# A change to a kernel

A Trainium2 kernel in Tile for eight cores. Each change is traced through the code before it is run; then its result is given, and at the end why.

## The inputs

From the reference program:

~~~python
D_MODEL = 1024
BATCH = 1
SEQ = 1024
DEPTH = 1
DEC_BATCH = 1
DEC_SEQ = 2048
PAST_LEN = 128
MIX_WIDTH = 2 * D_MODEL
W_A = MIX_WIDTH // 2
W_B = MIX_WIDTH - W_A
CHUNK = 128
A_HEADS = 4
A_HEAD_DIM = W_A // A_HEADS
B_GROUP_CH = 16
B_GROUPS = W_B // B_GROUP_CH
B_STATE = 64
N_DIR = 2
PROJ_COLS = 3 * W_A + 2 * W_B
EPS = 1e-6
DT_MIN = 1e-3
DT_MAX = 1e-1
kernel_name = "hymba_gmlp_s5_bidir_encoder"
_drawn_inputs = setup_float32
def setup_float32(seed: int = 0) -> dict:
    key = jax.random.key(0)
    ks = jax.random.split(key, 24)
    f32 = jnp.float32
    x_prompt = jax.random.normal(ks[0], (BATCH, SEQ, D_MODEL), f32)
    x_sample = jax.random.normal(ks[1], (DEC_BATCH, DEC_SEQ, D_MODEL), f32)
    norm_g = 1.0 + 0.05 * jax.random.normal(ks[2], (DEPTH, D_MODEL), f32)
    w_in = jax.random.normal(ks[3], (DEPTH, D_MODEL, PROJ_COLS), f32) * D_MODEL ** -0.5
    ln_g = 1.0 + 0.05 * jax.random.normal(ks[4], (DEPTH, W_A), f32)
    ln_b = 0.02 * jax.random.normal(ks[5], (DEPTH, W_A), f32)
    w_s = jax.random.normal(ks[6], (DEPTH, A_HEADS, CHUNK, CHUNK), f32) * CHUNK ** -0.5
    b_s = 1.0 + 0.1 * jax.random.normal(ks[7], (DEPTH, A_HEADS, CHUNK), f32)
    shp = (DEPTH, N_DIR, B_GROUPS, B_STATE)
    lam_re = -0.5 + 0.01 * jax.random.normal(ks[8], shp, f32)
    lam_im = math.pi * jnp.arange(B_STATE, dtype=f32) + 0.01 * jax.random.normal(ks[9], shp, f32)
    log_dt = jax.random.uniform(ks[10], (DEPTH, N_DIR, B_GROUPS), f32,
                                math.log(DT_MIN), math.log(DT_MAX))
    bshp = (DEPTH, N_DIR, B_GROUPS, B_STATE, B_GROUP_CH)
    b_re = jax.random.normal(ks[11], bshp, f32) * (2 * B_GROUP_CH) ** -0.5
    b_im = jax.random.normal(ks[12], bshp, f32) * (2 * B_GROUP_CH) ** -0.5
    cshp = (DEPTH, N_DIR, B_GROUPS, B_GROUP_CH, B_STATE)
    c_re = jax.random.normal(ks[13], cshp, f32) * (2 * B_STATE) ** -0.5
    c_im = jax.random.normal(ks[14], cshp, f32) * (2 * B_STATE) ** -0.5
    d_skip = jax.random.normal(ks[15], (DEPTH, W_B), f32)
    w_glu = jax.random.normal(ks[16], (DEPTH, W_B, W_B), f32) * W_B ** -0.5
    b_glu = 0.02 * jax.random.normal(ks[17], (DEPTH, W_B), f32)
    w_out = jax.random.normal(ks[18], (DEPTH, MIX_WIDTH, D_MODEL), f32) * MIX_WIDTH ** -0.5
    final_g = 1.0 + 0.05 * jax.random.normal(ks[19], (D_MODEL,), f32)
    return {"x_prompt": x_prompt, "x_sample": x_sample, "norm_g": norm_g, "w_in": w_in,
            "ln_g": ln_g, "ln_b": ln_b, "w_s": w_s, "b_s": b_s,
            "lam_re": lam_re, "lam_im": lam_im, "log_dt": log_dt,
            "b_re": b_re, "b_im": b_im, "c_re": c_re, "c_im": c_im,
            "d_skip": d_skip, "w_glu": w_glu, "b_glu": b_glu, "w_out": w_out,
            "final_g": final_g}
def setup_float32(seed=0):
    import zlib
    import numpy as np
    out = dict(_drawn_inputs(seed))
    spreads = {}
    factors = {'ln_g': 4.592,
     'ln_b': 8.0,
     'lam_re': 64.0,
     'lam_im': 38.792,
     'log_dt': 39.864,
     'b_re': 55.056,
     'b_im': 55.0,
     'c_re': 55.032,
     'c_im': 55.112,
     'b_glu': 64.0,
     'b_s': 3.395,
     'w_glu': 2.717}
    for name, (base, spread) in spreads.items():
        noise = np.random.default_rng([zlib.crc32(name.encode()), seed]).standard_normal(out[name].shape)
        drawn = base * np.exp(spread * noise) if base else spread * noise
        out[name] = __import__('jax').numpy.asarray(drawn.astype(out[name].dtype))
    for name, factor in factors.items():
        out[name] = (out[name] * factor).astype(out[name].dtype)
    return out
def setup_inputs():
    return {k: jnp.asarray(v).astype(jnp.bfloat16) for k, v in setup_float32(0).items()}
~~~

## The kernel

This version passes the check below.

~~~python
import math
from concourse import bass, mybir
from concourse.masks import make_identity
from concourse.kernels.custom_comms.mesh import tile_mesh_einops_device
from concourse.kernels.custom_comms.operand import DstId, remote_transfer
from concourse.libnrt import PhysicalAddress, get_dma_mask_from_physical, logical_to_physical_core_id
BF = mybir.dt.bfloat16
F32 = mybir.dt.float32
ACT = mybir.ActivationFunctionType
ALU = mybir.AluOpType
AX = mybir.AxisListType
GROUPS = [list(range(8))]
ALL = ("core_a", "core_b", "hbm")
EPS = 1e-6
MAGIC = 12582912.0
def input_shard_spec():
    return {
        "x_prompt": (None, ALL, None),
        "x_sample": (None, ALL, None),
        "lam_re": (None, None, ALL, None),
        "lam_im": (None, None, ALL, None),
        "log_dt": (None, None, ALL),
        "b_re": (None, None, ALL, None, None),
        "b_im": (None, None, ALL, None, None),
        "c_re": (None, None, ALL, None, None),
        "c_im": (None, None, ALL, None, None),
        "d_skip": (None, ALL),
    }
def kernel(tc, ins, outs):
    ET = mybir.EngineType
    with tc.manual_schedule(engines={ET.PE, ET.Activation, ET.SP, ET.Pool, ET.DVE}):
        build(tc, ins, outs)
def build(tc, ins, outs):
    nc = tc.nc
    P = 128
    V, G, S = nc.vector, nc.gpsimd, nc.scalar
    from contextlib import ExitStack
    with ExitStack() as es:
        wp = es.enter_context(tc.sbuf_pool(name="w", bufs=1))
        sp = es.enter_context(tc.sbuf_pool(name="s", bufs=1))
        rot = es.enter_context(tc.sbuf_pool(name="rot", bufs=2))
        ps = es.enter_context(tc.psum_pool(name="ps", bufs=1))
        dr = es.enter_context(tc.tile_pool(name="dr", bufs=1, space=bass.MemoryType.DRAM))
        def st(shape, dt=BF, name=None):
            return sp.tile(shape, dt, name=name)
        def s8(name, w=8):
            return st([P, w], F32, name=name)
        def tt(o, a, b, op, e=V):
            e.tensor_tensor(o, a, b, op=op)
        def psum(tag, shape, dt=F32, bufs=1):
            return ps.tile(shape, dt, name=tag, tag=tag, bufs=bufs)
        w_in = ins["w_in"][0, :, :].rearrange("(k p) c -> p k c", p=P)
        def load_w(name, src, c0, tag, pieces=2, e=nc.sync):
            t = wp.tile([P, 8, 1024], BF, name=name, tag=tag)
            n = 1024 // pieces
            for i in range(pieces):
                e.dma_start(out=t[:, :, n * i : n * i + n], in_=src[:, :, c0 + n * i : c0 + n * i + n])
            return t
        x_sb = sp.tile([P, 3, 1024], BF, name="x_sb", tag="XS")
        S.dma_start(out=x_sb[:, 0, :], in_=ins["x_prompt"][0, :, :])
        w_x = wp.tile([P, 8, 1024], BF, name="w_x", tag="wA")
        vec = st([64, P], name="vec")
        vec2 = vec[32:48, :]
        cnat = st([P, 2, P], name="cnat")
        bnat = st([P, 2, 8, 16], name="bnat")
        wsn = sp.tile([P, 4, P], BF, name="wsn", tag="WSN")
        ldt = st([8, 2], name="ldt")
        fg_b = st([P, 1024], name="fg_b")
        nc.sync.dma_start(out=vec[0:8, :], in_=ins["norm_g"][0, :].rearrange("(k p) -> k p", p=P))
        nc.sync.dma_start(out=ldt[:], in_=ins["log_dt"][:, :, :].rearrange("o d (r g) -> (o d r) g", g=2))
        nc.sync.dma_start(out=x_sb[:, 1, :], in_=ins["x_sample"][0, 0:P, :])
        for k in range(2):
            nc.sync.dma_start(
                out=w_x[:, 4 * k : 4 * k + 4, 0:512], in_=w_in[:, 4 * k : 4 * k + 4, 3072:3584]
            )
            if k == 0:
                for i, n in enumerate(["lam_re", "lam_im"]):
                    nc.sync.dma_start(
                        out=vec[8 + 8 * i : 16 + 8 * i, :],
                        in_=ins[n][:, :, :, :].rearrange("o d (r g) p -> (o d r) (g p)", g=2),
                    )
        nc.sync.dma_start(out=x_sb[:, 2, :], in_=ins["x_sample"][0, P : 2 * P, :])
        nc.sync.dma_start(out=w_x[:, :, 512:1024], in_=w_in[:, :, 3584:4096])
        for i, n in enumerate(["b_re", "b_im"]):
            nc.sync.dma_start(
                out=bnat[:, i, :, :],
                in_=ins[n][:, :, :, :, :].rearrange("o d (r g) p c -> (g p) (o d r) c", g=2),
            )
        for i, n in enumerate(["c_re", "c_im"]):
            src = ins[n][:, :, :, :, :].rearrange("o d (r g) c p -> (o d r) c g p", g=2)
            for g in range(2):
                nc.sync.dma_start(out=cnat[:, i, 64 * g : 64 * g + 64], in_=src[:, :, g, :])
        w_z = load_w("w_z", w_in, 2048, "wB")
        w_v = wp.tile([P, 8, 1024], BF, name="w_v", tag="wC")
        ident = st([P, P], name="ident")
        make_identity(nc, ident[:])
        eps = st([P, 1], F32, name="eps")
        G.memset(eps[:], EPS)
        mhalf = st([P, 1], F32, name="mhalf")
        G.memset(mhalf[:], -0.5)
        kk = st([P, 8, 16], F32, name="kk")
        kidx = sp.tile([P, 256], F32, name="kidx", tag="KX")
        io = dict(channel_multiplier=0, allow_small_or_imprecise_dtypes=True)
        G.iota(kk[:, 0:4, 0:8], [[0, 4], [-1, 8]], base=7, **io)
        G.iota(kk[:, 4:8, 0:8], [[0, 4], [1, 8]], base=0, **io)
        G.iota(kk[:, 0:4, 8:16], [[0, 4], [1, 8]], base=1, **io)
        G.iota(kk[:, 4:8, 8:16], [[0, 4], [-1, 8]], base=8, **io)
        G.iota(kidx[:], [[1, 256]], base=0, **io)
        def rstd_of(dst, src, scale, bias, tag):
            t = rot.tile([P, 1], F32, name="rs_" + tag)
            V.tensor_scalar(t[:], src, scale, bias, op0=ALU.mult, op1=ALU.add)
            G.tensor_tensor(dst, t[:], mhalf[:], op=ALU.pow)
        hT = sp.tile([P, 8, 384], BF, name="hT", tag="T3")
        vt = st([P, 64], F32, name="vt")
        ng, lre, lim, ldT = vt[:, 0:8], vt[:, 8:16], vt[:, 16:24], vt[:, 56:64]
        bgl, dsk = vt[:, 32:40], vt[:, 40:41]
        def sq_x(j):
            ss = rot.tile([P, 1], F32, name="ss")
            junk = rot.tile([P, 1024], BF, name="junk", tag="ob", bufs=1)
            S.activation(junk[:], x_sb[:, j, :], ACT.Square, accum_out=ss[:])
            return ss
        def rs_x(ss):
            rs = rot.tile([P, 1], F32, name="rs")
            rstd_of(rs[:], ss[:], 1.0 / 1024, EPS, "x")
            return rs
        def nrm_x(j, rs):
            xn = rot.tile([P, 1024], BF, name="xn", tag="xn")
            V.tensor_scalar(xn[:], x_sb[:, j, :], rs[:], None, op0=ALU.mult)
            return xn
        def tr_x(j, xn):
            tp = psum("tp", [P, 8, P], BF) if j == 2 else psum("y", [P, 8, P], BF, bufs=2)
            for k in range(8):
                nc.tensor.transpose(tp[:, k, :], xn[:, k * P : (k + 1) * P], ident[:])
            return tp
        def ev_x(j, tp):
            n = 4 if j < 2 else 8
            m = 2 if j == 0 else n
            for k in range(0, n, m):
                V.tensor_tensor(
                    hT[:, k : k + m, j * P : (j + 1) * P], tp[:, k : k + m],
                    ng[:, k : k + m].unsqueeze(2).to_broadcast([P, m, P]), op=ALU.mult,
                )
            for k in range(n, 8):
                S.mul(hT[:, k, j * P : (j + 1) * P], tp[:, k], ng[:, k : k + 1])
        xb = sp.tile([P, 3, 1024], BF, name="xb", tag="T1")
        def x_b(i, j, mid=None):
            pt = psum("mm", [P, 512], bufs=3)
            for k in range(8):
                if k == 4 and mid:
                    mid()
                nc.tensor.matmul(
                    pt[:], hT[:, k, j * P : (j + 1) * P], w_x[:, k, 512 * i : 512 * i + 512],
                    start=k == 0, stop=k == 7,
                )
            return lambda: S.copy(xb[:, j, 512 * i : 512 * i + 512], pt[:])
        warm = psum("u", [P, P], F32, bufs=2)
        def warm_up(n):
            for i in range(n):
                nc.tensor.matmul(warm[:], ident[:], ident[:], start=True, stop=True)
        vps = psum("y", [P, 64], BF, bufs=2)
        warm_up(28)
        nc.tensor.transpose(vps[:, 0:8], vec[0:8, :], ident[0:8, 0:8])
        warm_up(16)
        ss0 = rot.tile([P, 2], F32, name="ss0")
        SQ = 640
        junk0 = rot.tile([P, 1024], BF, name="junk0", tag="xn")
        junk1 = rot.tile([P, 1024 - SQ], F32, name="junk1", tag="xn")
        S.activation(junk0[:, :SQ], x_sb[:, 0, :SQ], ACT.Square, accum_out=ss0[:, 0:1])
        V.tensor_tensor_reduce(
            junk1[:], x_sb[:, 0, SQ:], x_sb[:, 0, SQ:], 1.0 / 1024, EPS,
            op0=ALU.mult, op1=ALU.add, accum_out=ss0[:, 1:2],
        )
        ldx = st([8, P], name="ldx")
        V.tensor_copy(
            ldx[:].rearrange("x (g p) -> x g p", g=2), ldt[:].unsqueeze(2).to_broadcast([8, 2, 64])
        )
        V.tensor_copy(vt[:, 0:8], vps[:, 0:8])
        ms0 = rot.tile([P, 1], F32, name="ms0")
        V.scalar_tensor_tensor(ms0[:], ss0[:, 0:1], 1.0 / 1024, ss0[:, 1:2], op0=ALU.mult, op1=ALU.add)
        rs0 = rot.tile([P, 1], F32, name="rs0")
        G.tensor_tensor(rs0[:], ms0[:], mhalf[:], op=ALU.pow)
        ss1 = sq_x(1)
        mask16 = st([P, 16], F32, name="mask16")
        V.tensor_reduce(
            mask16[:], ident[:].rearrange("p (g c) -> p c g", c=16), axis=AX.X, op=ALU.add
        )
        xn0 = nrm_x(0, rs0)
        rs1 = rs_x(ss1)
        tpx = psum("tp", [P, 8, P], BF)
        for k in range(8):
            nc.tensor.transpose(tpx[:, k, :], xn0[:, k * P : (k + 1) * P], ident[:])
        nc.tensor.transpose(vps[:, 56:64], ldx[:], ident[0:8, 0:8])
        nc.tensor.transpose(vps[:, 0:24], vec[0:24, :], ident[0:24, 0:24])
        ev_x(0, tpx)
        V.tensor_copy(vt[:, 8:24], vps[:, 8:24])
        V.tensor_copy(vt[:, 56:64], vps[:, 56:64])
        xn1 = nrm_x(1, rs1)
        warm_up(4)
        dt_ = s8("dt_")
        S.activation(dt_[:], ldT, ACT.Exp)
        ss2_ = sq_x(2)
        tp1 = []
        pt00 = x_b(0, 0, lambda: tp1.append(tr_x(1, xn1)))
        bc = lambda a, n: a.unsqueeze(2).to_broadcast([P, 8, n])
        zr, ya, nf, fr_ = s8("zr"), s8("ya"), s8("nf"), s8("fr_")
        tt(zr[:], lre, dt_[:], ALU.mult)
        V.scalar_tensor_tensor(ya[:], lim, 1.0 / (2 * math.pi), dt_[:], op0=ALU.mult, op1=ALU.mult)
        V.tensor_scalar(nf[:], ya[:], MAGIC, None, op0=ALU.add)
        ev_x(1, tp1[0])
        rs2_ = rs_x(ss2_)
        V.scalar_tensor_tensor(fr_[:], nf[:], MAGIC, ya[:], op0=ALU.subtract, op1=ALU.subtract)
        V.tensor_scalar(fr_[:], fr_[:], -1.0, None, op0=ALU.mult)
        xn2 = nrm_x(2, rs2_)
        angk = st([P, 8, 17], F32, name="angk")
        magk = st([P, 8, 17], F32, name="magk")
        tt(magk[:, :, 0:16], kk[:], bc(zr[:], 16), ALU.mult)
        V.tensor_copy(magk[:, :, 16:17], zr[:].unsqueeze(2))
        rho, th = s8("rho"), s8("th")
        S.activation(th[:], zr[:], ACT.Tanh, scale=0.5)
        S.activation(rho[:], zr[:], ACT.Exp, scale=8.0)
        S.activation(magk[:], magk[:], ACT.Exp)
        dum = st([P, 1], F32, name="dum")
        S.activation(dum[:], mhalf[:], ACT.Silu)
        tt(angk[:, :, 0:16], kk[:], bc(fr_[:], 16), ALU.mult)
        V.tensor_copy(angk[:, :, 16:17], fr_[:].unsqueeze(2))
        pt00()
        n1k = st([P, 8, 17], F32, name="n1k")
        sk = st([P, 8, 17], F32, name="sk")
        ck = st([P, 8, 17], F32, name="ck")
        V.tensor_scalar(n1k[:], angk[:], MAGIC, None, op0=ALU.add)
        V.scalar_tensor_tensor(n1k[:], n1k[:], MAGIC, angk[:], op0=ALU.subtract, op1=ALU.subtract)
        x_b(0, 1)()
        tp2 = tr_x(2, xn2)
        ev_x(2, tp2)
        phi = s8("phi")
        V.tensor_scalar(phi[:], fr_[:], 8.0, None, op0=ALU.mult)
        V.tensor_scalar(nf[:], phi[:], MAGIC, None, op0=ALU.add)
        V.scalar_tensor_tensor(phi[:], nf[:], MAGIC, phi[:], op0=ALU.subtract, op1=ALU.subtract)
        V.tensor_scalar(phi[:, 0:4], phi[:, 0:4], -1.0, None, op0=ALU.mult)
        den, t8 = s8("den"), s8("t8")
        tt(den[:], lre, lre, ALU.mult)
        tt(t8[:], lim, lim, ALU.mult)
        tt(den[:], den[:], t8[:], ALU.add)
        V.reciprocal(den[:], den[:])
        S.activation(sk[:], n1k[:], ACT.Sin, scale=-6.2831845)
        S.activation(ck[:], n1k[:], ACT.Sin, scale=3.1415925)
        magic = st([P, 1], F32, name="magic")
        V.memset(magic[:], MAGIC)
        tabc = sp.tile([P, 8, 256], BF, name="tabc", tag="TC")
        tabs = sp.tile([P, 8, 256], BF, name="tabs", tag="TS")
        angt = sp.tile([P, 6, 256], F32, name="angt", tag="uT")
        angu = sp.tile([P, 2, 256], F32, name="angu", tag="yT0")
        angs = {d: angt[:, n] if n < 6 else angu[:, n - 6] for n, d in enumerate((0, 4, 1, 5, 2, 6, 3, 7))}
        rnd = {}
        def table_ang(d):
            S.mul(angs[d], kidx[:], phi[:, d : d + 1])
            rnd[d] = rot.tile([P, 256], F32, name="rnd", tag=("a1", "a2")[d // 4])
            S.activation(rnd[d][:], kidx[:], ACT.Identity, scale=phi[:, d : d + 1], bias=magic[:])
        def table_arg(d):
            V.scalar_tensor_tensor(angs[d], rnd[d][:], MAGIC, angs[d], op0=ALU.subtract, op1=ALU.subtract)
        def table_sin(d):
            S.activation(tabs[:, d, :], angs[d], ACT.Sin, scale=-6.2831845)
            S.activation(angs[d], angs[d], ACT.Sin, scale=3.1415925)
            S.activation(angs[d], angs[d], ACT.Square)
            if d % 4:
                table_cos(d, G)
        def table_cos(d, e):
            e.tensor_scalar(tabc[:, d, :], angs[d], -2.0, 1.0, op0=ALU.mult, op1=ALU.add)
        x_b(1, 0)()
        table_ang(0)
        cps = psum("y", [P, 2, P], BF, bufs=2)
        for i in range(2):
            nc.tensor.transpose(cps[:, i, :], cnat[:, i, :], ident[:])
        x_b(0, 2)()
        xall_p = dr.tile([1024, P], BF, name="xall_p")
        xall_s = dr.tile([2048, P], BF, name="xall_s")
        tile_mesh_einops_device(
            tc, xall_p[:], xb[:, 0, :], rearrange="R p (S c) -> S (R p) c", sizes={"S": 8},
            replica_groups=GROUPS, stream="xp",
        )
        table_ang(4)
        table_ang(1)
        xk = sp.tile([P, 3, 1024], BF, name="xk", tag="T2")
        tt(ck[:], ck[:], ck[:], ALU.mult)
        h2 = s8("h2")
        V.tensor_scalar(h2[:], ck[:, :, 16], 2.0, None, op0=ALU.mult)
        V.tensor_scalar(ck[:], ck[:], -2.0, 1.0, op0=ALU.mult, op1=ALU.add)
        pr = st([P, 8, 17], F32, name="pr")
        pi = st([P, 8, 17], F32, name="pi")
        tt(pr[:], magk[:], ck[:], ALU.mult)
        tt(pi[:], magk[:], sk[:], ALU.mult)
        npi = st([P, 8, 8], F32, name="npi")
        V.tensor_scalar(npi[:], pi[:, :, 8:16], -1.0, None, op0=ALU.mult)
        cT = st([P, 2, 8, 16], F32, name="cT")
        crn = st([P, 2, 8, 16], name="crn")
        V.tensor_copy(cT[:, 0].rearrange("p x c -> p (x c)"), cps[:, 0])
        V.tensor_scalar(cT[:, 1].rearrange("p x c -> p (x c)"), cps[:, 1], -1.0, None, op0=ALU.mult)
        V.tensor_copy(crn[:], cT[:])
        nr, ni, fr, fi = s8("nr"), pi[:, :, 16], s8("fr"), s8("fi")
        V.scalar_tensor_tensor(nr[:], magk[:, :, 16], 1.0, th[:], op0=ALU.add, op1=ALU.mult)
        tt(nr[:], nr[:], ck[:, :, 16], ALU.mult)
        tt(nr[:], nr[:], h2[:], ALU.subtract)
        tt(fr[:], nr[:], lre, ALU.mult)
        tt(t8[:], ni, lim, ALU.mult)
        tt(fr[:], fr[:], t8[:], ALU.add)
        tt(fr[:], fr[:], den[:], ALU.mult)
        tt(fi[:], ni, lre, ALU.mult)
        tt(t8[:], nr[:], lim, ALU.mult)
        tt(fi[:], fi[:], t8[:], ALU.subtract)
        tt(fi[:], fi[:], den[:], ALU.mult)
        bb = st([P, 2, 8, 16], F32, name="bb")
        tb = st([P, 8, 16], F32, name="tb")
        tt(bb[:, 0], bnat[:, 0], bc(fr[:], 16), ALU.mult)
        tt(tb[:], bnat[:, 1], bc(fi[:], 16), ALU.mult)
        tt(bb[:, 0], bb[:, 0], tb[:], ALU.subtract)
        tt(bb[:, 1], bnat[:, 1], bc(fr[:], 16), ALU.mult)
        tt(tb[:], bnat[:, 0], bc(fi[:], 16), ALU.mult)
        tt(bb[:, 1], bb[:, 1], tb[:], ALU.add)
        def outer(dst, a, b_, e, pair, halves, parts=(0, 1)):
            for h in halves:
                r = slice(4 * h, 4 * h + 4)
                ar_, ai_ = (t[:, r].unsqueeze(3).to_broadcast([P, 4, 8, 16]) for t in a)
                br_, bi_ = (b_[:, i, r].unsqueeze(2).to_broadcast([P, 4, 8, 16]) for i in range(2))
                for i in parts:
                    ta, tb2 = pair()
                    e.tensor_tensor(ta, ar_, (br_, bi_)[i], op=ALU.mult)
                    e.tensor_tensor(tb2, ai_, (bi_, br_)[i], op=ALU.mult)
                    e.tensor_tensor(dst[:, i, r], ta, tb2, op=(ALU.subtract, ALU.add)[i])
        win = sp.tile([P, 2, 8, 8, 16], BF, name="win", tag="W4")
        og = sp.tile([P, 2, 4, 8, 16], F32, name="og", tag="zbT")
        pair_v = lambda: [rot.tile([P, 4, 8, 16], F32, name="ov", tag="xr")[:] for _ in range(2)]
        pair_g = lambda: [og[:, 0], og[:, 1]]
        table_ang(5)
        table_arg(0)
        table_arg(4)
        wout = st([P, 2, 8, 8, 16], name="wout")
        outer(wout, (pr[:, :, 8:16], npi[:]), cT, G, pair_g, (0,))
        outer(win, (pr[:, :, 0:8], pi[:, :, 0:8]), bb, V, pair_v, (0, 1))
        bblk = st([P, 2, 8, 2, 16], name="bblk")
        x_b(1, 1)()
        table_ang(2)
        table_sin(0)
        x_b(1, 2)()
        table_ang(6)
        table_sin(4)
        for d in (1, 5):
            table_arg(d)
        def b_blk():
            G.memset(bblk[:], 0.0)
            for g in range(2):
                r = slice(64 * g, 64 * g + 64)
                G.tensor_copy(bblk[r, :, :, g, :], bb[r])
        tile_mesh_einops_device(
            tc, xall_s[:].rearrange("(r j p) c -> r j p c", r=8, j=2), xb[:, 1:3, :],
            rearrange="R p j (S c) -> S R j p c", sizes={"S": 8}, replica_groups=GROUPS, stream="xs",
        )
        nc.sync.dma_start(out=xk[:, 0, :], in_=xall_p[:].rearrange("(k s) c -> k (s c)", s=8))
        nc.sync.dma_start(out=w_v[:, :, 0:512], in_=w_in[:, :, 1024:1536])
        nc.sync.dma_start(out=xk[:, 1:3, :], in_=xall_s[:].rearrange("(t k s) c -> k t (s c)", t=2, s=8))
        w_zb = load_w("w_zb", w_in, 4096, "wA")
        nc.sync.dma_start(out=w_v[:, :, 512:1024], in_=w_in[:, :, 1536:2048])
        nc.sync.dma_start(out=vec2[8:9, :], in_=ins["d_skip"][:, :])
        nc.sync.dma_start(out=vec2[0:8, :], in_=ins["b_glu"][0, :].rearrange("(k p) -> k p", p=P))
        nc.sync.dma_start(out=wsn[:], in_=ins["w_s"][0, :, :, :].rearrange("h p q -> p h q"))
        lng_b = sp.tile([P, 1024], BF, name="lng_b", tag="W4")
        nc.sync.dma_start(out=lng_b[:], in_=ins["ln_g"][:, :].to_broadcast([P, 1024]))
        lnb2 = st([P, 1024], name="lnb2")
        rank2 = st([P, 4, P], name="rank2")
        G.memset(lnb2[:], 0.0)
        G.memset(lnb2[0:2, :], 1.0)
        G.memset(rank2[:], 0.0)
        nc.sync.dma_start(out=lnb2[0:1, :], in_=ins["ln_b"][:, :])
        nc.sync.dma_start(out=rank2[1:2], in_=ins["b_s"][:, :, :])
        nc.sync.dma_start(out=fg_b[:], in_=ins["final_g"][:].unsqueeze(0).to_broadcast([P, 1024]))
        PIECES = tuple((32 * m, 32, 256 * m) for m in range(4))
        for a, n, o in PIECES:
            w = 8 * n
            for g in range(P // n):
                nc.sync.dma_start(
                    out=x_sb[n * g : n * g + n, 2, o : o + w],
                    in_=ins["x_sample"][0, P + a : P + a + n, w * g : w * g + w],
                )
        fgh, pairs = {}, {}
        def load_pieces():
            t = sp.tile([P, 256], BF, name="fgh", tag="WSN")
            q = sp.tile([P, P], F32, name="pairs", tag="KX")
            fgh[32], pairs[32] = t, q[:]
            for g in range(4):
                nc.sync.dma_start(
                    out=t[32 * g : 32 * g + 32, :],
                    in_=ins["final_g"][256 * g : 256 * g + 256].unsqueeze(0).to_broadcast([32, 256]),
                )
            tt(q[:, 0:64], ident[:, 0:64], ident[:, 64:128], ALU.add, G)
            tt(q[:, 0:32], q[:, 0:32], q[:, 32:64], ALU.add, G)
            for g in range(1, 4):
                G.tensor_copy(q[:, 32 * g : 32 * g + 32], q[:, 0:32])
        ones = st([P, 1], name="ones")
        G.memset(ones[:], 1.0)
        def late_vec():
            vps2 = psum("y", [P, 32], BF, bufs=2)
            nc.tensor.transpose(vps2[:, 0:9], vec2[0:9, :], ident[32:41, 32:41])
            V.tensor_scalar(vt[:, 32:40], vps2[:, 0:8], 0.5, None, op0=ALU.mult)
            V.tensor_copy(vt[:, 40:41], vps2[:, 8:9])
        outer(wout, (pr[:, :, 8:16], npi[:]), cT, G, pair_g, (1,))
        hbt = sp.tile([P, 7296], BF, name="hbt", tag="HB")
        hb = hbt[:, 0:6272].rearrange("p (i d c) -> p i d c", i=2, d=8)
        G.memset(hb[:, :, 0:4, 1:2], 0.0)
        G.memset(hb[:, :, 0:4, 133:134], 0.0)
        G.memset(hb[:, :, 4:8, 130:131], 0.0)
        G.memset(hb[:, :, 4:8, 390:391], 0.0)
        winT = sp.tile([P, 2, 8, P], BF, name="winT", tag="winT")
        def win_T(i):
            wt = psum("y", [P, 8, P], BF, bufs=2)
            for d in range(8):
                nc.tensor.transpose(wt[:, d, :], win[:, i, d].rearrange("p s c -> p (s c)"), ident[:])
            S.copy(winT[:, i], wt[:])
        kdr = dr.tile([P, 240], BF, name="kdr")
        toep = hbt[:, 6272:7296].rearrange("p (g f) -> p g f", g=8)
        def lags():
            kps = psum("mm", [P, 240], bufs=3)
            for r in range(4):
                o = kps[32 * r : 32 * r + 32, :]
                lf = [bblk[:, i, r].rearrange("p g c -> p (g c)") for i in range(2)]
                lb = [bblk[:, i, 4 + r].rearrange("p g c -> p (g c)") for i in range(2)]
                first = True
                for i in range(2):
                    mm = [
                        (o[:, 0:112], lb[i], wout[:, i, 4 + r, 1:8, :].rearrange("p t c -> p (t c)")),
                        (o[:, 112:128], lb[i], crn[:, i, 4 + r, :]),
                        (o[:, 112:128], lf[i], crn[:, i, r, :]),
                        (o[:, 128:240], lf[i], wout[:, i, r, 0:7, :].rearrange("p t c -> p (t c)")),
                    ]
                    for n, (oo, l, rr) in enumerate(mm):
                        nc.tensor.matmul(
                            oo, l, rr, start=first, stop=i == 1 and n == 3,
                            skip_group_check=True, tile_position=(0, 32 * r),
                        )
                        first = False
            kall = st([P, 240], name="kall")
            V.tensor_copy(kall[:], kps[:])
            V.scalar_tensor_tensor(
                kall[:, 112:128], mask16[:], dsk, kps[:, 112:128], op0=ALU.mult, op1=ALU.add
            )
            nc.sync.dma_start(out=kdr[:], in_=kall[:])
            for s in range(8):
                nc.sync.dma_start(
                    out=toep[16 * s : 16 * s + 16, :, :],
                    in_=kdr[:, 16 * (7 - s) : 16 * (7 - s) + 128].rearrange("(g c) f -> c g f", c=16),
                )
        X8 = sp.tile([P, 8, 384], BF, name="X8", tag="X8")
        xgs = {}
        def x_g(t):
            xg = xgs[t] = rot.tile([P, 8, 8, 16], BF, name="xg", tag="xn")
            S.copy(xg[:], xk[:, t, :].rearrange("k (s g c) -> k g s c", s=8, c=16))
        def x_8(t):
            tp = psum("y", [P, 8, P], BF, bufs=2)
            xg = xgs[t]
            for g in range(8):
                nc.tensor.transpose(tp[:, g, :], xg[:, g].rearrange("k s c -> k (s c)"), ident[:])
            V.tensor_copy(X8[:, :, t * P : (t + 1) * P], tp[:])
        def scan(seq, r, before_h=None):
            k0, n, c0 = ((0, 128, 2), (128, 256, 134))[seq]
            ub = rot.tile([P, 2, 2, n], BF, name="ub", tag="ub", bufs=3)
            for d in range(2):
                dp = d * 4 + r
                up = psum("u", [P, 2, 256], bufs=2)
                for g in range(2):
                    for i in range(2):
                        nc.tensor.matmul(
                            up[64 * g : 64 * g + 64, i, 0:n],
                            winT[:, i, dp, 64 * g : 64 * g + 64],
                            X8[:, 2 * r + g, k0 : k0 + n],
                            start=i == 0, stop=i == 1, skip_group_check=True, tile_position=(0, 64 * g),
                        )
                S.copy(ub[:, :, d, :], up[:, :, 0:n])
            tc_, ts_ = (t[:].rearrange("p (d r) k -> p d r k", d=2)[:, :, r, 0:n] for t in (tabc, tabs))
            a1 = rot.tile([P, 2, n], BF, name="a1", tag="a1")
            a2 = rot.tile([P, 2, n], BF, name="a2", tag="a2")
            if seq == 0 and r == 0:
                table_cos(0, V)
                table_cos(4, V)
            gg = rot.tile([P, 2, 2, n], BF, name="up_", tag="up_")
            tt(a1[:], ub[:, 0], tc_, ALU.mult)
            tt(a2[:], ub[:, 1], ts_, ALU.mult)
            tt(gg[:, 0], a1[:], a2[:], ALU.add)
            tt(a1[:], ub[:, 1], tc_, ALU.mult)
            tt(a2[:], ub[:, 0], ts_, ALU.mult)
            tt(gg[:, 1], a1[:], a2[:], ALU.subtract)
            for i in range(2):
                for d in range(2):
                    dp = d * 4 + r
                    o = gg[:, i, d, :]
                    if d:
                        o = rev(o)
                    V.tensor_tensor_scan(
                        o, rho[:, dp : dp + 1].to_broadcast([P, n]), o, 0.0, op0=ALU.mult, op1=ALU.add
                    )
            if before_h:
                before_h()
            for i, op in ((0, ALU.subtract), (1, ALU.add)):
                b1 = rot.tile([P, 2, n], BF, name="b1", tag="b1")
                b2 = rot.tile([P, 2, n], BF, name="b2", tag="b2")
                tt(b1[:], gg[:, i], tc_, ALU.mult)
                tt(b2[:], gg[:, 1 - i], ts_, ALU.mult)
                hv = hb[:, i].rearrange("p (d r) k -> p d r k", d=2)[:, :, r, :]
                tt(hv[:, :, c0 : c0 + n], b1[:], b2[:], op, G)
        yks, yTs = {}, {}
        def y_out(t):
            yp = [psum("u" if t == 2 else "y", [P, 4, P], bufs=2) for _ in range(2)]
            for g in range(8):
                nc.tensor.matmul(
                    yp[g % 2][:, g // 2, :], X8[:, g, t * P : (t + 1) * P], toep[:, g, :],
                    start=g < 2, stop=False, skip_group_check=True,
                )
            c0 = 2 if t == 0 else 134 + (t - 1) * P
            for r in range(4):
                for d in range(2):
                    cc = c0 - 1 if d == 0 else c0 + 1
                    for i in range(2):
                        for g in range(2):
                            rows = slice(64 * g, 64 * g + 64)
                            nc.tensor.matmul(
                                yp[g][:, r, :], hb[rows, i, d * 4 + r, cc : cc + P],
                                wout[rows, i, d * 4 + r].rearrange("p t c -> p (t c)"),
                                start=False, stop=r == 3 and d == 1 and i == 1, skip_group_check=True,
                                tile_position=(64 * g, 0),
                            )
            yk = yks[t] = rot.tile([P, 8, P], BF, name="yk", tag="yk")
            yv = yk[:].rearrange("k t (r g c) -> k r g t c", g=2, c=16)
            for g in range(2):
                S.activation(
                    yv[:, :, g], yp[g][:].rearrange("k r (t c) -> k r t c", c=16), ACT.Gelu_apprx_tanh
                )
        def y_T(t):
            if t == 0:
                yTs[0] = sp.tile([P, 1, 1024], BF, name="yT0", tag="yT0")
            if t == 1:
                yTs[1] = sp.tile([P, 2, 1024], BF, name="yT1", tag="TC")
            yT = yTs[min(t, 1)]
            tp = psum("y", [P, 8, P], BF, bufs=2) if t == 2 else psum("tp", [P, 8, P], BF)
            for s in range(8):
                nc.tensor.transpose(tp[:, s, :], yks[t][:, s, :], ident[:])
            S.mul(yT[:, max(t - 1, 0), :].rearrange("c (k s) -> c k s", s=8), tp[:].rearrange("c s k -> c k s"), 0.5)
        gyall = sp.tile([P, 3072], BF, name="gyall", tag="T2")
        gyp = gyall[:, 0:1024].rearrange("p (s f) -> p s f", s=8)
        gys = gyall[:, 1024:3072].rearrange("p (s f) -> p s f", s=8)
        def send_y(seq):
            src = yTs[seq][:].rearrange("c t f -> c (t f)")
            tile_mesh_einops_device(
                tc, (gyp, gys)[seq][:], src.rearrange("c (s f) -> c s f", s=8),
                rearrange="R P S F -> S P R F", replica_groups=GROUPS, stream=f"y{seq}",
            )
        uT = sp.tile([P, 8, 384], BF, name="uT", tag="uT")
        zT = st([P, 8, 384], name="zT")
        zbT = st([P, 8, 384], name="zbT")
        def proj_T(w, c, func, dst):
            pt = psum("mm", [P, 384], bufs=3)
            for k in range(8):
                nc.tensor.matmul(pt[:], w[:, k, c * P : (c + 1) * P], hT[:, k, :], start=k == 0, stop=k == 7)
            S.activation(dst[:, c, :], pt[:], func)
        vn = sp.tile([P, 3, 1024], BF, name="vn", tag="T1")
        gvs = {}
        def proj_v(j, i):
            if i == 0:
                gvs[j] = (
                    rot.tile([P, 1024], F32, name="gv", tag="xr"), rot.tile([P, 2, 6], F32, name="bst")
                )
            gv, bst = gvs[j]
            pt = psum("mm", [P, 512], bufs=3)
            for k in range(8):
                nc.tensor.matmul(
                    pt[:], hT[:, k, j * P : (j + 1) * P], w_v[:, k, 512 * i : 512 * i + 512],
                    start=k == 0, stop=k == 7,
                )
            S.activation(gv[:, 512 * i : 512 * i + 512], pt[:], ACT.Gelu_apprx_tanh)
            V.bn_stats(bst[:, i, :], gv[:, 512 * i : 512 * i + 512])
            if i == 1:
                mv = rot.tile([P, 2], F32, name="mv")
                V.bn_aggr(mv[:], bst[:].rearrange("p a b -> p (a b)"))
                rv = rot.tile([P, 1], F32, name="rv")
                rstd_of(rv[:], mv[:, 1:2], 1.0, EPS, "v")
                nm = rot.tile([P, 1], F32, name="nm")
                V.tensor_scalar(nm[:], mv[:, 0:1], rv[:], -1.0, op0=ALU.mult, op1=ALU.mult)
                lns[j] = gv, rv, nm
        lns = {}
        def ln_v(j):
            gv, rv, nm = lns[j]
            S.activation(gv[:], gv[:], ACT.Identity, scale=rv[:], bias=nm[:])
            G.tensor_tensor(vn[:, j, :], gv[:], lng_b[:], op=ALU.mult)
        wsT = st([P, 4, P], name="wsT")
        def spatial():
            tp = psum("tp", [P, 4, P], BF)
            for h in range(4):
                nc.tensor.transpose(tp[:, h, :], wsn[:, h, :], ident[:])
            S.copy(wsT[:], tp[:])
        def row_sums():
            rsp = psum("mm", [1, 512], bufs=3)
            nc.tensor.matmul(rsp[:], ones[:], wsT[:].rearrange("p h q -> p (h q)"), start=True, stop=True)
            S.copy(rank2[0:1], rsp[:].rearrange("o (h q) -> o h q", h=4))
        svb = []
        def bias_table():
            t = sp.tile([P, 8, P], F32, name="svb", tag="winT")
            for h in range(2):
                pt = psum("mm", [P, 4, P], bufs=3)
                for n in range(4):
                    c = 4 * h + n
                    nc.tensor.matmul(
                        pt[:, n], lnb2[:, c * P : (c + 1) * P], rank2[:, c // 2],
                        start=n == 0, stop=n == 3, skip_group_check=True,
                    )
                S.copy(t[:, 4 * h : 4 * h + 4], pt[:])
            svb.append(t)
        def gmlp(c, j0, j1):
            n = j1 - j0
            sv = psum("mm", [P, n, P], bufs=3) if n == 1 else psum("u", [P, n, P], bufs=2)
            for j in range(n):
                nc.tensor.matmul(
                    sv[:, j], vn[:, j0 + j, c * P : (c + 1) * P], wsT[:, c // 2, :],
                    start=j == 0, stop=j == n - 1, skip_group_check=True,
                )
            cols = uT[:, c, j0 * P : j1 * P].rearrange("p (j q) -> p j q", j=n)
            t = rot.tile([P, n, P], F32, name="svt", tag="svt")
            tt(t[:], sv[:], svb[0][:, c].unsqueeze(1).to_broadcast([P, n, P]), ALU.add)
            tt(cols, t[:], cols, ALU.mult, V if n == 1 or c % 3 else G)
        ybT = sp.tile([P, 8, 384], BF, name="ybT", tag="T3")
        def glu(t):
            gy = gyp if t == 0 else gys[:, :, (t - 1) * P : t * P]
            sg = rot.tile([P, 8, P], F32, name="sg0", tag="xr")
            def gate(c0):
                r = slice(c0, c0 + 4)
                yb = ybT[:, r, t * P : (t + 1) * P]
                V.scalar_tensor_tensor(yb, sg[:, r], 1.0, gy[:, r, :], op0=ALU.add, op1=ALU.mult)
                tt(yb, yb, zbT[:, r, t * P : (t + 1) * P], ALU.mult)
            for c in range(8):
                pt = psum("mm", [P, P], bufs=3)
                for k in range(8):
                    nc.tensor.matmul(
                        pt[:], wl["g"][:, k, c * P : (c + 1) * P], gy[:, k, :], start=k == 0, stop=k == 7
                    )
                S.activation(sg[:, c], pt[:], ACT.Tanh, bias=bgl[:, c : c + 1])
                if c == 3:
                    gate(0)
            return lambda: gate(4)
        def write_rows(dst, ob, fin):
            nc.sync.dma_start(out=dst[:, 0], in_=ob[:])
            for a, b in ((1, 4), (4, 8)):
                nc.sync.dma_start(out=dst[:, a:b], in_=fin[:, a - 1 : b - 1])
        def run(gen):
            while True:
                try:
                    next(gen)
                except StopIteration as e:
                    return e.value
        def out_first(hooks):
            fin = wp.tile([P, 7, 1024], BF, name="fin", tag="wD")
            rows = out_rows(0, hooks)
            next(rows)
            with tc.collective(
                replica_groups=GROUPS, shared_outs=[fin[:]], sems=2, stream="o0"
            ) as tcc:
                ob = run(rows)
                send_to_root(tc, tcc, fin[:], ob[:], tcc.sems)
            for arm in tc.SwitchCoreId([mybir.EngineType.SP]):
                if arm.logical % 8 == 0:
                    write_rows(outs[0][0, :, :].rearrange("(r p) d -> p r d", p=P), ob, fin)
        def out_rows(j, hooks={}):
            xr = rot.tile([P, 1024], F32, name="xr", tag="xr")
            xf = sp.tile([P, 1024], F32, name="xf", tag="TS")
            ssh = rot.tile([P, 3], F32, name="ssh")
            cuts = (0, 512, 896, 1024)
            for i in range(3):
                h = slice(cuts[i], cuts[i + 1])
                n = cuts[i + 1] - cuts[i]
                pt = psum("mm", [P, n], bufs=3)
                for m in range(16):
                    k = (m + 8) % 16 if j == 0 else m
                    src = uT if k < 8 else ybT
                    nc.tensor.matmul(
                        pt[:], src[:, k % 8, j * P : (j + 1) * P], w_o[k // 8][:, k % 8, h],
                        start=m == 0, stop=m == 15,
                    )
                    for f in hooks.get((i, m), ()):
                        f()
                tt(xr[:, h], pt[:], x_sb[:, j, h], ALU.add)
                junk = rot.tile([P, n], BF, name="junk2", tag="ob", bufs=1)
                S.activation(junk[:], xr[:, h], ACT.Square, accum_out=ssh[:, i : i + 1])
                tt(xf[:, h], xr[:, h], fg_b[:, h], ALU.mult, G)
                if i == 0:
                    yield
            s01 = rot.tile([P, 1], F32, name="s01")
            tt(s01[:], ssh[:, 0:1], ssh[:, 1:2], ALU.add)
            V.tensor_scalar(s01[:], s01[:], 1.0 / 1024, EPS, op0=ALU.mult, op1=ALU.add)
            rs = rot.tile([P, 1], F32, name="rs2")
            rstd_of(rs[:], ssh[:, 2:3], 1.0 / 1024, s01[:], "o")
            ob = rot.tile([P, 1024], BF, name="ob", tag="xn")
            V.tensor_scalar(ob[:, 0:512], xf[:, 0:512], rs[:], None, op0=ALU.mult)
            V.tensor_scalar(ob[:, 512:1024], xf[:, 512:1024], rs[:], None, op0=ALU.mult)
            return ob
        def out_second():
            fin = sp.tile([P, 7, 1024], BF, name="fin1", tag="HB")
            with tc.collective(
                replica_groups=GROUPS, shared_outs=[fin[:]], sems=2, stream="o1"
            ) as tcc:
                ob = run(out_rows(1))
                send_to_root(tc, tcc, fin[:], ob[:], tcc.sems)
            for arm in tc.SwitchCoreId([mybir.EngineType.SP]):
                if arm.logical % 8 == 0:
                    dst = outs[1][0, :, :].rearrange("(r j p) d -> p j r d", j=2, p=P)[:, 0]
                    write_rows(dst, ob, fin)
        def out_third():
            fin2 = wp.tile([P, 7, 1024], BF, name="fin2", tag="wB")
            obh = sp.tile([P, 1024], BF, name="obh", tag="X8")
            with tc.collective(
                replica_groups=GROUPS, shared_outs=[fin2[:]], sems=8, stream="o2"
            ) as tcc:
                def send(m):
                    a, n, o = PIECES[m]
                    send_to_root(
                        tc, tcc, fin2[a : a + n], obh[:, o : o + 8 * n], tcc.sems[2 * m : 2 * m + 2], P // n
                    )
                out_pieces(obh, send)
            rows = outs[1][0, :, :].rearrange("(r j p) c -> p j r c", j=2, p=P)[:, 1]
            for arm in tc.SwitchCoreId([mybir.EngineType.SP]):
                if arm.logical % 8 == 0:
                    for a, n, o in PIECES:
                        dst = rows[a : a + n]
                        nc.sync.dma_start(
                            out=dst[:, 0].rearrange("t (g c) -> g t c", c=8 * n), in_=obh[:, o : o + 8 * n]
                        )
                        for r0, r1 in ((1, 4), (4, 8)):
                            nc.sync.dma_start(out=dst[:, r0:r1], in_=fin2[a : a + n, r0 - 1 : r1 - 1])
        def out_pieces(obh, send):
            xf2 = sp.tile([P, 1024], F32, name="xf2", tag="TS")
            def rs_of(m, ssh):
                last = len(PIECES) - 1
                pss = psum("y", [P, 1], bufs=2)
                rs = rot.tile([P, 1], F32, name="rs2")
                for i in range(1 + (m == last)):
                    nc.tensor.matmul(
                        pss[:], pairs[PIECES[m][1]], ssh[:, i : i + 1], start=i == 0, stop=i == (m == last)
                    )
                S.activation(rs[:], pss[:], ACT.Sqrt, scale=1.0 / 1024, bias=eps[:])
                V.reciprocal(rs[:], rs[:])
                return rs
            def finish(m, rs):
                a, n, o = PIECES[m]
                end = o + 8 * n
                mid = end if end < 1024 else o + 4 * n
                V.tensor_scalar(obh[:, o:mid], xf2[:, o:mid], rs[:], None, op0=ALU.mult)
                if mid < end:
                    S.mul(obh[:, mid:end], xf2[:, mid:end], rs[:])
                send(m)
            prev = None
            for m, (a, n, o) in enumerate(PIECES):
                t0, width = 2 * P + a, 8 * n
                ssh = rot.tile([P, 2], F32, name="ssh2")
                cuts = (0, width) if m < len(PIECES) - 1 else (0, width - 128, width)
                for i in range(len(cuts) - 1):
                    c0, w = cuts[i], cuts[i + 1] - cuts[i]
                    cols = slice(o + c0, o + c0 + w)
                    pt = psum("mm", [P, w], bufs=3)
                    last = m == len(PIECES) - 1
                    if last:
                        nc.tensor.matmul(
                            pt[:], ident[:], x_sb[:, 2, cols], start=True, stop=False, skip_group_check=True
                        )
                    for k in range(16):
                        if 0 < m < len(PIECES) - 1 and k == 11:
                            rs = rs_of(*prev)
                        src = uT if k < 8 else ybT
                        for g in range(P // n):
                            nc.tensor.matmul(
                                pt[n * g : n * g + n, :], src[:, k % 8, t0 : t0 + n],
                                w_o[k // 8][:, k % 8, width * g + c0 : width * g + c0 + w],
                                start=not last and k == 0, stop=k == 15,
                                skip_group_check=True, tile_position=(0, n * g),
                            )
                    if last and i == 0:
                        rs = rs_of(*prev)
                    if 0 < m < len(PIECES) - 1:
                        finish(m - 1, rs)
                    y = pt
                    if m < len(PIECES) - 1:
                        y = rot.tile([P, w], F32, name="xr", tag="xr")
                        tt(y[:], pt[:], x_sb[:, 2, cols], ALU.add)
                    junk = rot.tile([P, w], BF, name="junk2", tag="ob", bufs=1)
                    S.activation(junk[:], y[:], ACT.Square, accum_out=ssh[:, i : i + 1])
                    if prev and i == 0 and m == len(PIECES) - 1:
                        finish(m - 1, rs)
                    tt(xf2[:, cols], y[:], fgh[n][:, c0 : c0 + w], ALU.mult)
                prev = m, ssh
            finish(len(PIECES) - 1, rs_of(*prev))
        dense = [lambda c=c: proj_T(w_z, c, ACT.Silu, zT) for c in range(8)]
        dense += [lambda c=c: proj_T(w_zb, c, ACT.Silu, zbT) for c in range(8)]
        dense += [lambda j=j, i=i: proj_v(j, i) for j in range(3) for i in range(2)]
        u_ = [lambda c=c: proj_T(wl["u"], c, ACT.Gelu_apprx_tanh, uT) for c in range(8)]
        dense += u_
        wo_src = ins["w_out"][0, :, :].rearrange("(k p) c -> p k c", p=P)
        w_o, wl = [], {}
        def load_u():
            wl["u"] = load_w("w_u", w_in, 0, "wD")
        def load_g():
            wl["g"] = load_w("w_g", ins["w_glu"][0, :, :].rearrange("(k p) c -> p k c", p=P), 0, "wB", 1)
        at = {
            2: [lambda: x_g(0)],
            4: [lambda: win_T(0), b_blk],
            5: [lambda: win_T(1), lambda: x_8(0), lambda: table_sin(1)],
            6: [lambda: scan(0, 0), lambda: table_sin(5)],
            7: [lambda: (table_arg(2), table_arg(6), table_ang(3)), lambda: x_g(1)],
            8: [lambda: scan(0, 1), lambda: table_sin(2), lambda: (table_ang(7), table_arg(3), table_arg(7))],
            9: [lambda: table_sin(6), lambda: x_g(2), load_u],
            10: [lambda: x_8(1), late_vec],
            11: [lambda: scan(0, 2), lambda: table_sin(3)],
            12: [lags, lambda: x_8(2), lambda: table_sin(7)],
            13: [lambda: scan(0, 3), load_g],
            14: [spatial],
            15: [lambda: scan(1, 0), row_sums],
            16: [lambda: w_o.append(load_w("w_o0", wo_src[:, 0:8, :], 0, "wA", 1))],
            19: [lambda: scan(1, 1, lambda: ln_v(0))],
            20: [lambda: y_out(0)],
            22: [
                lambda: y_T(0),
                lambda: send_y(0),
                lambda: scan(1, 2),
            ],
            23: [lambda: ln_v(1)],
            24: [lambda: ln_v(2)],
            25: [lambda: scan(1, 3)],
            28: [bias_table],
            27: [lambda: w_o.append(load_w("w_o1", wo_src[:, 8:16, :], 0, "wC", 1, S)), load_pieces],
        }
        for n, f in enumerate(dense):
            for g in at.get(n, ()):
                g()
            f()
        for c in range(8):
            tt(uT[:, c, :], uT[:, c, :], zT[:, c, :], ALU.mult)
        gate0 = glu(0)
        for c in range(2):
            gmlp(c, 0, 1)
        y_out(1)
        for c in range(2, 5):
            gmlp(c, 0, 1)
        gate0()
        y_out(2)
        hooks = {(0, m): [lambda c=c: gmlp(c, 0, 1)] for m, c in ((2, 5), (3, 6), (5, 7))}
        hooks[0, 1] = [lambda: y_T(1)]
        hooks[0, 4] = [lambda: y_T(2), lambda: send_y(1)]
        for c in range(8):
            hooks[(0, 9 + 2 * c) if c < 4 else (1, 4 * c - 14)] = [lambda c=c: gmlp(c, 1, 3)]
        out_first(hooks)
        glu(1)()
        out_second()
        glu(2)()
        S.activation(dum[:], eps[:], ACT.Sqrt)
        out_third()
def rev(a):
    n = a.shape[-1]
    (ps_, pn), (s, _) = a.ap
    return bass.AP(a.tensor, a.offset + (n - 1) * s, [[ps_, pn], [-s, n]])
def send_to_root(tc, tcc, fin, ob, sems, groups=1):
    for arm in tc.SwitchCoreId([mybir.EngineType.Pool]):
        rank = arm.logical % 8
        phys = [
            logical_to_physical_core_id(arm.logical - rank + r, arm.node_id_4, trn_type="TRN2")
            for r in range(8)
        ]
        masks = [get_dma_mask_from_physical(p, phys[0]) for p in phys]
        pa = PhysicalAddress.from_phys(phys[0], node_id=arm.node_id_4)
        if rank:
            n = ob.shape[0] // groups
            def part(mask, g):
                bits = [b for b in range(mask.bit_length()) if mask >> b & 1]
                return sum(1 << b for b in bits[g::groups])
            w = ob.shape[1]
            tcc.remote_dma_fused(
                [
                    remote_transfer(
                        dst_ids=[DstId(rid=pa.rid, pnc=pa.pnc)],
                        dma_engine_mask=part(masks[rank], g),
                        remote_sem=sems[rank // 4].sem,
                        src=ob[g * n : g * n + n],
                        dst=fin[:, rank - 1, g * w : g * w + w],
                    )
                    for g in range(groups)
                ]
            )
        else:
            tcc.wait_entry_barrier(synchronizes=[fin])
            for h, (a, b) in enumerate(((1, 4), (4, 8))):
                tcc.wait_inc(
                    sems[h], sum(m.bit_count() for m in masks[a:b]), acquire=[fin[:, a - 1 : b - 1]]
                )
~~~

## The check

Each version is built for the chip and then run in the instruction-level simulator with its race detector on. The run must end, and the outputs must be finite and agree with the reference within bounds. A version can fail by a data race, a semaphore race, a deadlock, NaN or inf, wrong values, a read of memory that it has not written, or a refusal by the build. The simulator fills memory that was never written with NaN and refuses most reads of bytes that still belong to an earlier tile. Tile gives a tile its slot at its first write; tiles of one tag take their slots in the order in which the code first writes them, while other ready work may be reordered; a deadlock over slots is found when the kernel is built.

## Change 1, to the kernel above

~~~diff
--- before.py
+++ after.py
@@ -203,10 +203,10 @@
         pt00 = x_b(0, 0, lambda: tp1.append(tr_x(1, xn1)))
         bc = lambda a, n: a.unsqueeze(2).to_broadcast([P, 8, n])
         zr, ya, nf, fr_ = s8("zr"), s8("ya"), s8("nf"), s8("fr_")
+        ev_x(1, tp1[0])
         tt(zr[:], lre, dt_[:], ALU.mult)
         V.scalar_tensor_tensor(ya[:], lim, 1.0 / (2 * math.pi), dt_[:], op0=ALU.mult, op1=ALU.mult)
         V.tensor_scalar(nf[:], ya[:], MAGIC, None, op0=ALU.add)
-        ev_x(1, tp1[0])
         rs2_ = rs_x(ss2_)
         V.scalar_tensor_tensor(fr_[:], nf[:], MAGIC, ya[:], op0=ALU.subtract, op1=ALU.subtract)
         V.tensor_scalar(fr_[:], fr_[:], -1.0, None, op0=ALU.mult)
@@ -809,10 +809,10 @@
             7: [lambda: (table_arg(2), table_arg(6), table_ang(3)), lambda: x_g(1)],
             8: [lambda: scan(0, 1), lambda: table_sin(2), lambda: (table_ang(7), table_arg(3), table_arg(7))],
             9: [lambda: table_sin(6), lambda: x_g(2), load_u],
-            10: [lambda: x_8(1), late_vec],
+            10: [lambda: x_8(1)],
             11: [lambda: scan(0, 2), lambda: table_sin(3)],
             12: [lags, lambda: x_8(2), lambda: table_sin(7)],
-            13: [lambda: scan(0, 3), load_g],
+            13: [lambda: scan(0, 3), late_vec, load_g],
             14: [spatial],
             15: [lambda: scan(1, 0), row_sums],
             16: [lambda: w_o.append(load_w("w_o0", wo_src[:, 0:8, :], 0, "wA", 1))],
~~~

### Trace

1. The diff, hunk by hunk.
- Hunk 1: `ev_x(1, tp1[0])` moves from after the `nf` line to before the `zr` line. It touches the PSUM tile of tag "y" made by `tr_x(1, xn1)`, `hT[:, :, 128:256]` and `ng`; `zr`, `ya` and `nf` slide behind it.
- Hunk 2, entry 10: `late_vec` is dropped, leaving `x_8(1)`.
- Hunk 2, entry 13: `late_vec` is put between `scan(0, 3)` and `load_g`. It touches a "y" tile (2 buffers), `vec2[0:9]`, and `vt[:, 32:41]`.

2. Hunk 1, existence of the operand: is `tp1[0]` set by then? `x_b(0, 0, lambda: tp1.append(tr_x(1, xn1)))` calls `mid()` when `k == 4`, inside the call, and only returns the evacuation as a lambda. So the list has its element before the moved line is reached.

3. Hunk 1, engines. `ev_x(1, ...)` has n = 4 and m = 4: one Vector multiply for k 0..3 and four `S.mul` for k 4..7. The lines it jumps over are all Vector (`tt`, `scalar_tensor_tensor`, `tensor_scalar`), so Scalar's order is the same as before: `dt_` Exp, `sq_x(2)`, then the four `S.mul`. Vector now waits on the transposes one place earlier.

4. Could that wait form a cycle? The transposes need `xn1`, made by `nrm_x(1, rs1)` earlier on Vector, and matmuls 0..3 of `x_b(0, 0)`, which read `hT[:, 0:4, 0:128]`, written by `ev_x(0, tpx)` earlier. Matmuls 4..7 read the other Scalar-written parts. None of these needs `zr`, `ya` or `nf`. `zr` reads `vt[:, 8:16]`, copied before, and `dt_`, issued before. `fr_` still follows `nf` and `ya`. Hunk 1 only shifts time.

5. Hunk 2, who writes the bytes that `late_vec` writes? `bgl, dsk = vt[:, 32:40], vt[:, 40:41]`. All writes to `vt`: `vt[:, 0:8]`, `vt[:, 8:24]`, `vt[:, 56:64]` in the opening, and in `late_vec` `vt[:, 32:40]` and `V.tensor_copy(vt[:, 40:41], vps2[:, 8:9])`. Column 40 has no other writer, and `vt` comes from the one-buffer pool "s" under its own name.

6. Who reads them? `bgl` is read in `glu` as the bias of the Tanh, called after the `dense` loop, so behind entry 13. `dsk` is read in `lags`: `V.scalar_tensor_tensor(kall[:, 112:128], mask16[:], dsk, kps[:, 112:128], op0=ALU.mult, op1=ALU.add)`.

7. The loop `for n, f in enumerate(dense)` runs `at.get(n, ())` in order. Trips before: at n = 10, `x_8(1)`, `late_vec`; at n = 12, `lags` reads column 40 after it was written. Trips now: n = 10 gives `x_8(1)` only; n = 11 gives `scan(0, 2)` and `table_sin(3)`; n = 12 runs `lags`; n = 13 runs `scan(0, 3)`, then `late_vec`. The read of `dsk` now comes before its only write.

8. Could scheduling put the write first? Both instructions are on Vector, whose queue the Trainium skill gives as strict FIFO, and the kernel is built under `tc.manual_schedule` with the Vector engine listed. Dependencies follow program order too: the read in trip 12 followed by the write in trip 13 is a write-after-read, which holds the write back. So the read comes first on every schedule.

9. What does the read find? `vt[:, 40:41]` is 4 bytes per partition in a tile already given its slot, never written, so filled with NaN. As a per-partition scalar it would multiply `mask16`, making all 16 columns of `kall[:, 112:128]` NaN; even the mask's zeros would not help. Were nothing refused, `kdr`, `toep` and the matmuls of `y_out` would carry it towards every output. The read itself is the first event, at trip 12.

10. The moved "y" allocation: order becomes `x_8(1)`, `x_8(2)`, `late_vec`, then `y_out(0)`. `x_8(2)`'s tile is drained by its own Vector copy and `late_vec`'s by two Vector operations, so the two buffers recycle. `vec2` was loaded long before; its DMAs sit on the sync queue ahead of entry 13. No cycle there.

11. Forecast: hunk 1 is harmless, and the moved `late_vec` is otherwise legal. The certain fault is `lags` reading `dsk` before any write, on every schedule. The event met first is the read of never-written bytes; NaN in the outputs would be its consequence.

Verdict before the run: it reads memory that it has not written, or goes out of bounds (chance of passing: 3 in 100).

### Result

The version read memory that it had not written, or went out of bounds.

~~~text
concourse.bass_interp.WorkerFailure: Worker process crashed during simulation: 1 (exit code 1), 2 (exit code 1), 3 (exit code 1), 4 (exit code 1), 5 (exit code 1), 6 (exit code 1), 7 (exit code 1)
Worker 1 raised RuntimeError: Attempt to read data for sbuf tensor vt_155 (id: 22) accessed memory that's uninitialized
(The other workers' errors are in this exception's `raised`, and on stderr.)
~~~

## Trying a fix

Steps 7 to 9 found it: `vt_155` (id 22) in worker 1's message is the tile `vt`, and the unwritten bytes are `dsk`, column 40, read by `lags` in entry 12. `late_vec` must precede `lags`; the front of entry 12 is the latest entry slot, so the delay mostly survives.

~~~diff
--- before.py
+++ after.py
@@ -812,6 +812,6 @@
             10: [lambda: x_8(1)],
             11: [lambda: scan(0, 2), lambda: table_sin(3)],
-            12: [lags, lambda: x_8(2), lambda: table_sin(7)],
-            13: [lambda: scan(0, 3), late_vec, load_g],
+            12: [late_vec, lags, lambda: x_8(2), lambda: table_sin(7)],
+            13: [lambda: scan(0, 3), load_g],
             14: [spatial],
             15: [lambda: scan(1, 0), row_sums],
~~~

Column 40 is now written by `late_vec` just before `lags` reads it, and `bgl` is written long before `glu`. The "y" tiles keep the passing kernel's order: `x_8(1)`, `late_vec`, `x_8(2)`. `scan(0, 2)`, now ahead of `late_vec`, takes only "u" PSUM tiles and needs nothing from it. No space is added. A second fault hidden in hunk 1 is the remaining risk, and steps 2 to 4 leave little room for one. Chance of passing: 96 in 100.

The patched version passed the check.

The run confirms the patch: with `late_vec` ahead of `lags` in entry 12, the version passes, though it was not run on a chip. The patch cures the fault and adds no order beyond the one that the read needs. It gives up the last step of the delay, from entry 12 to 13. Hunk 1 passed only together with this patch and was not tested alone. No other printed place needs mending.

## Why change 1 failed

Bytes must be written before they are read, by the check as stated and by the message. Both instructions are on Vector, which `tc.manual_schedule` lists, and dependencies follow program order too, so their order in the code decides. Before the change, `late_vec` in entry 10 ran two entries ahead of `lags`, and nothing else protected the read.

A chip would be harmed, by the code's order (not run): the skip term would be scaled by stale SBUF bytes in place of `d_skip`, and would flow through `kdr` and `toep` into `y_out`.

The trace in hindsight. The forecast was right. Steps 5 to 8 decided it, and they hold. Step 3 miscounts at its end: Vector waits on the transposes three instructions earlier (`zr`, `ya` and `nf`), not one place earlier; the verdict does not rest on it. Step 10's order for "y" holds too: `scan(0, 3)` and entries 14 to 19 take no "y" tile. The patched version bears out step 4 on hunk 1, since the earlier `ev_x(1, tp1[0])` builds and runs in it. It does not test `late_vec` at entry 13, but the failing version reached the simulation, and a deadlock over slots is found at the build, so step 10's finding on slots is borne out as well.

To carry over. When a helper that fills columns of a shared tile is moved later in a schedule table, list every view of those columns and check that each reader still comes after the writer, in a later entry or later in the same entry.
